# A change to a kernel

A Trainium2 kernel in raw Bass. Each change is traced through the code before it is run; then its result is given, and at the end why.

## The inputs

From the reference program:

~~~python
D_MODEL = 1024
BATCH = 1
SEQ = 256
DEPTH = 2
D_MIX = D_MODEL
CONV_CH = D_MIX // 4
CONV_WIDTH = 31
MLA_HEADS = 6
MLA_NOPE = 64
MLA_ROPE = 32
MLA_V = 64
MLA_Q_RANK = 256
MLA_KV_RANK = 128
DIFF_HEADS = 6
DIFF_HD = 32
DIFF_V = 2 * DIFF_HD
IN_COLS = 2 * CONV_CH + MLA_Q_RANK + MLA_KV_RANK + MLA_ROPE + 3 * DIFF_HEADS * DIFF_V
D_FF = 2816
N_EXPERTS = 8
TOP_K = 2
N_DENSE = (DEPTH + 1) // 2
N_MOE = DEPTH // 2
Q_BLOCK = 128
ROPE_THETA = 10000.0
RMS_EPS = 1e-6
LN_EPS = 1e-5
kernel_name = 'hybrid_conv_mla_diffattn_moe'
_drawn_inputs = setup_inputs
def setup_inputs(seed: int = 0) -> dict:
    key = jax.random.key(seed)
    ks = list(jax.random.split(key, 32))
    def nrm(shape, scale):
        return scale * jax.random.normal(ks.pop(), shape, jnp.float32)
    def gain(shape):
        return 1.0 + nrm(shape, 0.02)
    D, C, L = D_MODEL, CONV_CH, DEPTH
    return {
        'x': nrm((BATCH, SEQ, D), 1.0),
        'attn_norm': gain((L, D)),
        'w_in': nrm((L, D, IN_COLS), D ** -0.5),
        'b_glu': nrm((L, 2 * C), 0.02),
        'w_dw': nrm((L, CONV_WIDTH, C), CONV_WIDTH ** -0.5),
        'b_dw': nrm((L, C), 0.02),
        'conv_ln_g': gain((L, C)),
        'conv_ln_b': nrm((L, C), 0.02),
        'w_pw': nrm((L, C, C), C ** -0.5),
        'b_pw': nrm((L, C), 0.02),
        'q_norm': gain((L, MLA_Q_RANK)),
        'w_uq': nrm((L, MLA_Q_RANK, MLA_HEADS * (MLA_NOPE + MLA_ROPE)), MLA_Q_RANK ** -0.5),
        'kv_norm': gain((L, MLA_KV_RANK)),
        'w_ukv': nrm((L, MLA_KV_RANK, MLA_HEADS * (MLA_NOPE + MLA_V)), MLA_KV_RANK ** -0.5),
        'lambda_q1': nrm((L, DIFF_HD), 0.1),
        'lambda_k1': nrm((L, DIFF_HD), 0.1),
        'lambda_q2': nrm((L, DIFF_HD), 0.1),
        'lambda_k2': nrm((L, DIFF_HD), 0.1),
        'diff_subln': gain((L, DIFF_V)),
        'w_out': nrm((L, D_MIX, D), D_MIX ** -0.5),
        'ffn_norm': gain((L, D)),
        'w_gate_dense': nrm((N_DENSE, D, D_FF), D ** -0.5),
        'w_up_dense': nrm((N_DENSE, D, D_FF), D ** -0.5),
        'w_down_dense': nrm((N_DENSE, D_FF, D), D_FF ** -0.5),
        'w_router': nrm((N_MOE, D, N_EXPERTS), D ** -0.5),
        'w_gate_exp': nrm((N_MOE, N_EXPERTS, D, D_FF), D ** -0.5),
        'w_up_exp': nrm((N_MOE, N_EXPERTS, D, D_FF), D ** -0.5),
        'w_down_exp': nrm((N_MOE, N_EXPERTS, D_FF, D), D_FF ** -0.5),
        'final_norm': gain((D,)),
    }
def setup_inputs(seed=0):
    import zlib
    import numpy as np
    out = dict(_drawn_inputs(seed))
    spreads = {}
    factors = {'b_glu': 3.384,
     'conv_ln_g': 3.262,
     'conv_ln_b': 9.226,
     'q_norm': 8.0,
     'kv_norm': 7.732,
     'final_norm': 26.765,
     'b_pw': 6.217,
     'diff_subln': 4.838,
     'ffn_norm': 3.218}
    for name, (base, spread) in spreads.items():
        noise = np.random.default_rng([zlib.crc32(name.encode()), seed]).standard_normal(out[name].shape)
        drawn = base * np.exp(spread * noise) if base else spread * noise
        out[name] = __import__('jax').numpy.asarray(drawn.astype(out[name].dtype))
    for name, factor in factors.items():
        out[name] = (out[name] * factor).astype(out[name].dtype)
    return out
~~~

## The kernel

This version passes the check below. Parts that the changes do not touch are left out, as marked.

~~~python
import math
from contextlib import ExitStack
import numpy as np
import concourse.bass as bass
from concourse import mybir
ALU = mybir.AluOpType
ACT = mybir.ActivationFunctionType
AX = mybir.AxisListType
F32 = mybir.dt.float32
F32R = mybir.dt.float32r
I32 = mybir.dt.int32
U32 = mybir.dt.uint32
P = 128
D = 1024
T = 256
TT = T // P
KT = D // P
LAYERS = 2
# ... lines 19 to 26 left out
FF = 2816
NE = 8
# ... lines 29 to 38 left out
NIN = len(IN_PIECES)
NOUT = 4
FC = 256
NCH = FF // FC
NFF = 3 * NCH
PIECE = 2048
RAW_A, RAW_M, SPLIT = 4, 11, 3
NA = 2 * (NIN + NOUT) + NFF
DIRECT = (4, 5, 6, 7, 8)
NR = NA - LAYERS * len(DIRECT)
ITEMS_MAX = NE + 3
# ... lines 50 to 66 left out
CS_CENTRED = CS_TAPS + 1
CS_NORMED = CS_CENTRED + 1
CS = CS_NORMED + 3
# ... lines 70 to 75 stand in the diff
    order = [("G", 0), ("U", 0)]
    for c in range(1, NCH):
        order += [("G", c), ("U", c), ("D", c - 1)]
    return order + [("D", NCH - 1)]
ORDER = ff_order()
EW = 2 * FC
EC = (FF + EW - 1) // EW
def expert_width(c):
    return min(EW, FF - c * EW)
def expert_order():
    def up(kind, c):
        return [(kind, c, part) for part in range(expert_width(c) // FC)]
# ... lines 88 to 136 left out
def build(nc, a, out):
    with ExitStack() as ctx:
        region = [ctx]
        def sb(name, shape, dt=F32):
            return region[0].enter_context(nc.sbuf_tensor(name, shape, dt))
        def sem(name):
            return ctx.enter_context(nc.semaphore(name))
        bank = [ctx.enter_context(nc.psum_tensor(f"bank{i}", [P, 512], F32)) for i in range(8)]
# ... lines 145 to 158 left out
        half_neg = sb("half_neg", [P, 1])
# ... lines 160 to 162 left out
        upper_r = sb("upper_r", [P, P], F32R)
        ones_r = sb("ones_r", [P, P], F32R)
# ... lines 165 to 170 stand in the diff
        wq_nope = sb("wq_nope", [P, 2, HEADS, NOPE])
        wq_rope = sb("wq_rope", [P, 2, HEADS, ROPE])
# ... lines 173 to 178 left out
        dw_rows = sb("dw_rows", [LAYERS * TAPS, CONV])
        dw = sb("dw", [P, 2, LAYERS * TAPS])
        sub_g = sb("sub_g", [P, LAYERS])
        lam_in = sb("lam_in", [P, 4, LAYERS, HD])
# ... lines 183 to 187 left out
        region[0] = temps
# ... lines 189 to 214 left out
        region[0] = dense
# ... lines 216 to 221 left out
        dense.close()
        mixers.close()
        region[0] = ctx
        onehot = sb("onehot", [P, TT, P], F32R)
        onehot_t = sb("onehot_t", [P, TT, P], F32R)
        slot_i = sb("slot_i", [P, 1], U32)
# ... lines 228 to 235 stand in the diff
        idx = sb("idx", [P, TT, NE], U32)
        idf = sb("idf", [P, TT, NE])
        gap = sb("gap", [P, TT])
        e2 = sb("e2", [P, TT])
        w_top = sb("w_top", [P, 3, TT])
        oh = sb("oh", [P, 2, TT, NE])
# ... lines 242 to 250 left out
        rank = sb("rank", [P, NE])
        sel = sb("sel", [P, 3, NE])
        junk = sb("junk", [P, 15, NE])
        it_f = sb("it_f", [P, 4])
        it_i = sb("it_i", [P, 4], I32)
        pos_item = sb("pos_item", [P, TT, ITEMS_MAX + 1])
# ... lines 257 to 264 stand in the diff
        y_lo = hT_lo[:, 4:8, :].rearrange("p a b -> p (a b)")
        spare = xn[:].rearrange("p t d -> p (t d)")
# ... lines 267 to 269 left out
        xg = spare[:, 2 * EW:2 * EW + D]
# ... lines 271 to 291 left out
        piece_used = sem("piece_used")
# ... lines 293 to 305 left out
        mid_mm = sem("mid_mm")
# ... lines 307 to 333 left out
        x_upd = sem("x_upd")
# ... lines 335 to 352 left out
        yhi_done = sem("yhi_done")
        ylo_done = [sem(f"ylo_done{h}") for h in range(2)]
        scat_mm = [sem(f"scat_mm{q}") for q in range(4)]
# ... lines 356 to 360 left out
        rows_out = sem("rows_out")
        slot_mm = sem("slot_mm")
# ... lines 363 to 368 stand in the diff
        split_pieces = [n for n in range(NA) if n not in direct_pieces]
        def ring_no(n):
            return split_pieces.index(n) if n < NA else NR + n - NA
        def raw_slot(n):
            return raw_a[:, n % RAW_A, :], raw_in[n % RAW_A], 16 * (n // RAW_A + 1)
        trunk_uses = [len(range(s, NA, RAW_A)) if s < RAW_A else 0 for s in range(RAW_M)]
        def expert_slot(i, j):
            s = j % RAW_M
            tile = raw_a[:, s, :] if s < RAW_A else raw_m[:, s - RAW_A, :]
            return tile, raw_in[s], 16 * (trunk_uses[s] + j // RAW_M + 1) + i * (16 * NFF // RAW_M)
# ... lines 379 to 396 left out
        def expert_done(i, kind, c):
            return NA + E_ORDER.index((kind, c, expert_width(c) // FC - 1)) + 1 + i * NFF
# ... lines 399 to 410 left out
        def load_rows(eng, part):
# ... lines 412 to 418 left out
            for dst, src in moves[part]:
                eng.dma_start(dst, src).then_inc(early_in, 16)
        @block.sync
        def _(sp):
            for t in range(TT):
                sp.dma_start(x[:, t, :], a["x"][0, t * P:(t + 1) * P, :]).then_inc(x_in[t], 16)
            sp.dma_start(consts[:], a["table1"]).then_inc(early_in, 16)
            def load(n, src, view):
                if n >= RAW_A:
                    if n - RAW_A in direct_pieces:
                        sp.wait_ge(piece_used, n - RAW_A + 1)
                    else:
                        sp.wait_ge(lo_ready, ring_no(n - RAW_A) + 1)
                t, s, _ = raw_slot(n)
                sp.dma_start(view(t), src).then_inc(s, 16)
            def load_small(l):
                sp.dma_start(w_pw[:], a["w_pw"][l].rearrange("(k p) n -> p k n", p=P)).then_inc(small_in, 16)
                for c in range(2):
                    heads = a["w_uq"][l, c * P:(c + 1) * P, :].rearrange("p (h d) -> p h d", h=HEADS)
                    sp.dma_start(wq_nope[:, c], heads[:, :, 0:NOPE]).then_inc(small_in, 16)
                    sp.dma_start(wq_rope[:, c], heads[:, :, NOPE:QD]).then_inc(small_in, 16)
                heads = a["w_ukv"][l].rearrange("p (h d) -> p h d", h=HEADS)
                sp.dma_start(wk_nope[:], heads[:, :, 0:NOPE]).then_inc(small_in, 16)
                sp.dma_start(w_v[:], heads[:, :, NOPE:]).then_inc(small_in, 16)
            for l in range(LAYERS):
# ... lines 444 to 455 left out
                if l == 0:
                    sp.wait_ge(mid_mm, MID)
# ... lines 458 to 462 left out
            def expert_loads(e, i, first):
                for j, (kind, c, part) in enumerate(E_ORDER):
                    if first and j < RAW_A:
                        sp.wait_ge(lo_ready, ring_no(max(n for n in range(NA) if n % RAW_A == j)) + 1)
                    elif first and j < RAW_M:
                        sp.wait_ge(x_upd, 12)
                    else:
                        sp.wait_ge(lo_ready, NR + j - RAW_M + 1 + i * NFF)
                    t, s, _ = expert_slot(i, j)
                    one = bass.ds(e, 1)
                    if kind == "D":
                        f0 = c * EW + part * FC
                        src = a["w_down_exp"][0][one, f0:f0 + FC, :].rearrange("e (k p) n -> p (e k) n", p=P)
                    else:
                        w = a["w_gate_exp" if kind == "G" else "w_up_exp"][0]
                        rows = PIECE // expert_width(c) * P
# ... lines 479 to 485 stand in the diff
            n_items = sp.value_load(it_i[0:1, 0:1], min_val=NE, max_val=ITEMS_MAX)
            for j in range(3):
                e = sp.value_load(it_i[0:1, 1 + j:2 + j], min_val=0, max_val=NE - 1)
                with sp.If(n_items > NE + j):
                    expert_loads(e, NE + j, False)
            sp.wait_ge(xn_ready, TT * 2 * LAYERS + 1)
            sp.dma_start(out[0, 0:P, :], xn[:, 0, :]).then_inc(out_sent, 16)
            sp.wait_ge(out_sent, 16 * TT)
        @block.gpsimd
        def _(pool):
            nc.gpsimd.memset(ones[:], 1.0).then_inc(const_set, 1)
            nc.gpsimd.memset(half_neg[:], -0.5).then_inc(const_set, 1)
# ... lines 498 to 512 left out
            for m, name in enumerate(["lambda_q1", "lambda_k1", "lambda_q2", "lambda_k2"]):
                pool.dma_start(lam_in[:, m].rearrange("p l d -> p (l d)"),
                               a[name].rearrange("(o l) d -> o (l d)", o=1).broadcast_to([P, LAYERS * HD])
                               ).then_inc(params_in, 16)
            pool.dma_start(wr[:], a["w_router"][0].rearrange("(k p) e -> p k e", p=P)).then_inc(params_in, 16)
            for l in range(LAYERS):
                if l > 0:
                    norm_pow(2 * l)
                    pool.wait_ge(x_upd, 8)
                    zeros()
                pool.wait_ge(small_in, 16 * N_SMALL * (l + 1))
                half = ROPE // 2
# ... lines 525 to 530 stand in the diff
                norm_pow(2 * l + 1)
            pool.wait_ge(gfin_in, 16)
            pool.wait_ge(hT_mm, 16)
            for t in range(TT):
                nc.gpsimd.tensor_tensor(xn[:, t, :], xn[:, t, :], g_bc[:], ALU.mult).then_inc(h_rows, 1)
# ... lines 536 to 538 left out
            pool.dma_start(g_bc[:], a["final_norm"].rearrange("(o d) -> o d", o=1).broadcast_to([P, D])
                           ).then_inc(gfin_in, 16)
            def fetch(i, first=False):
                if not first:
                    pool.wait_ge(pad_done, i)
                pool.wait_ge(slot_ready, i + 1)
                nc.gpsimd.tensor_tensor(pool_pad[:], half_neg[:], half_neg[:], ALU.mult).then_inc(pad_done, 1)
                nc.gpsimd.indirect_dma_start(xg, None, rows_dram, bass.IndirectOffsetOnAxis(slot_i[:, 0:1], 0),
                                             bounds_check=T - 1, oob_is_err=False
                                             ).then_inc(xg_in, 16)
            pool.wait_ge(rows_out, 16 * TT)
            fetch(0, first=True)
            pool.wait_ge(items_ready, 1)
# ... lines 552 to 557 stand in the diff
        def head_of(k):
            return (k, k // 2) if k < HEADS else (2 * (5 - k // 2) + k % 2, 5 - k // 2)
        def hi_of(n):
# ... lines 561 to 564 left out
        def _(act):
            A = nc.scalar.activation
            def split(n):
# ... lines 568 to 570 left out
                if ring_no(n) >= SPLIT:
                    act.wait_ge(piece_used, split_pieces[ring_no(n) - SPLIT] + 1)
                A(hi_of(n)[:, 0:w], t[:, 0:w], ACT.Copy).then_inc(hi_ready, 1)
            def split_expert(i, j):
                t, s, v = expert_slot(i, j)
                act.wait_ge(s, v)
                act.wait_ge(piece_used, NA + j - SPLIT + 1 + i * NFF)
                A(hi_of(NA + j), t, ACT.Copy).then_inc(hi_ready, 1)
            def norm_squares(j, upd=None):
                for t in range(TT):
                    if upd is None:
                        act.wait_ge(x_in[t], 16)
                    else:
                        act.wait_ge(x_upd, upd + 2 * t + 2)
                    A(xn[:, t, :], x[:, t, :], ACT.Square, accum_out=ss[:, t:t + 1]).then_inc(sumsq, 1)
# ... lines 586 to 597 left out
            A(vecs[:], bank[4][:, 0:V_END], ACT.Copy).then_inc(setup_a, 1)
            act.wait_ge(setup_a, 1)
            for l in range(LAYERS):
# ... lines 601 to 610 left out
                if l == 0:
                    act.wait_ge(setup_t, 2)
                    A(dw[:], bank[7][:, 0:2 * LAYERS * TAPS].rearrange("p (c w) -> p c w", c=2),
                      ACT.Copy).then_inc(setup_a, 1)
# ... lines 615 to 618 left out
                def mid(g):
                    act.wait_ge(mid_mm, MID * l + g + 1)
                def mid_inc(ins):
                    ins.then_inc(mid_act, 1)
# ... lines 623 to 632 left out
                def copy_transposed(k):
# ... lines 634 to 636 left out
                    A(pt_sb[:, k % 2, :], bank[T_BANK[k % 2]][:, 0:3 * P], ACT.Copy).then_inc(pt_mla, 1)
# ... lines 638 to 642 left out
                for p in range(NIN):
# ... lines 644 to 666 left out
                    else:
                        src = b[:, 0:384].rearrange("p (t h d) -> p t h d", t=TT, h=3)
# ... lines 669 to 726 left out
                for k in range(SLOTS + 3):
# ... lines 728 to 747 left out
                    if k % 2 == 0 and 3 <= j < 6:
                        act.wait_ge(pv_mm, SLOTS * l + 2 * j + 2)
                        A(hT_hi[:, 2 + 5 - j, :], bank[O_BANK[j % 2]][:, 0:T], ACT.Copy).then_inc(cat_hi["mla"], 1)
# ... lines 751 to 786 left out
                if l == 0:
                    norm_evac(1, V_FFN)
                    for j, (kind, c) in enumerate(ORDER):
                        if j + 2 < NFF:
                            split(f0 + j + 2)
                        if kind == "G":
                            act.wait_ge(piece_used, dense_done("G", c))
                            for f in range(2):
                                A(d_g[:, f, :], bank[f][:, T:2 * T], ACT.Copy).then_inc(g_copied, 1)
                        if kind == "U":
                            act.wait_ge(piece_used, dense_done("U", c))
                            for f in range(2):
                                if c >= 1:
                                    act.wait_ge(prod_done, 2 * (c - 1) + f + 1)
                                A(d_u[:, f, :], bank[2 + f][:, T:2 * T], ACT.Copy).then_inc(u_copied, 1)
# ... lines 802 to 806 left out
                            for f in range(2):
                                act.wait_ge(prod_done, 2 * c + f + 1)
                                if c >= 2:
                                    act.wait_ge(piece_used, dense_done("D", c - 2))
                                A(d_hi[:, c % 2, f, :], d_prod[:, c % 2, f, :], ACT.Copy).then_inc(act_hi, 1)
# ... lines 812 to 814 left out
            A(lg_t[:], bank[4][0:2 * NE, 0:T], ACT.Copy).then_inc(logits_out, 1)
            for t in range(TT):
                act.wait_ge(h_rows, t + 1)
                A(ht_hi[:, t, :], xn[:, t, :], ACT.Copy).then_inc(ht_split, 1)
            act.wait_ge(route_v, RV_GAP)
            A(e2[:], gap[:], ACT.Exp).then_inc(route_a, 1)
            def first_gather_evac():
                for h in range(4):
                    act.wait_ge(gather_mm, h + 1)
                    part, b = (sel_hi, bank[6 + h]) if h < 2 else (sel_lo, bank[h - 2])
                    h0 = 4 * (h % 2)
                    A(part[:, h0:h0 + 4, :], b[:].rearrange("p (k s) -> p k s", k=4), ACT.Copy).then_inc(gathered, 1)
            def fetched_evac(i):
                for h in range(2):
                    act.wait_ge(gather_mm, 4 + 2 * i + h + 1)
# ... lines 830 to 835 stand in the diff
                    else:
                        with act.If(more):
                            split_expert(i, j + 2)
                    w = expert_width(c)
                    if kind == "G" and last_part(kind, c, part):
                        act.wait_ge(piece_used, expert_done(i, "G", c))
                        act.wait_ge(prod_done, GU0 + c + i * EC)
                        A(m_sg[:, 0:w], bank[0][:, 0:w], ACT.Silu).then_inc(sg_done, 1)
                    if kind == "U" and c == 2 and part == 0:
                        act.wait_ge(onehot_tmm, i + 1)
                        A(onehot_t[:], bank[6][:, 0:TT * P].rearrange("p (t s) -> p t s", t=TT),
                          ACT.Copy).then_inc(onehot_tdone, 1)
                    tc = transposed_after(kind, c, part)
                    if tc is not None:
                        act.wait_ge(act_t, tc + 1 + i * EC)
                        if tc >= 2:
                            act.wait_ge(piece_used, expert_done(i, "D", tc - 2))
                        nf = expert_width(tc) // P
                        A(m_hi[:, tc % 2, 0:nf, :], bank[2 + tc % 2][:, 0:nf * P].rearrange("p (f s) -> p f s", f=nf),
# ... lines 855 to 863 stand in the diff
            act.wait_ge(items_ready, 1)
# ... lines 865 to 871 stand in the diff
        def _(dve):
            V = nc.vector
            def split(n):
                w = trunk_width.get(n, PIECE)
                dve.wait_ge(hi_ready, ring_no(n) + 1)
                V.tensor_tensor(lo_of(n)[:, 0:w], raw_slot(n)[0][:, 0:w], hi_of(n)[:, 0:w].bitcast(F32),
                                ALU.subtract).then_inc(lo_ready, 1)
            def split_expert(i, j):
                dve.wait_ge(hi_ready, NR + j + 1 + i * NFF)
                V.tensor_tensor(lo_of(NA + j), expert_slot(i, j)[0], hi_of(NA + j).bitcast(F32),
                                ALU.subtract).then_inc(lo_ready, 1)
# ... lines 883 to 893 left out
            def update_and_norm(j, add):
                add(0)
                add(1)
                add(2)
                norm_ms(j, 0)
                add(3)
                norm_rows(j, 0)
                norm_ms(j, 1)
                norm_rows(j, 1)
            def norm_evac(j, g0):
                for k in range(KT):
                    dve.wait_ge(hThi_done, KT * j + 2 * (k // 2) + 2)
                    V.scalar_tensor_tensor(hT_lo[:, k, :], bank[k // 2][:, (k % 2) * T:(k % 2 + 1) * T],
                                           vecs[:, g0 + k:g0 + k + 1], hT_hi[:, k, :].bitcast(F32),
                                           ALU.mult, ALU.subtract).then_inc(hTlo_done, 1)
            def add_to_x(q, done, a, banks):
# ... lines 910 to 912 left out
                else:
                    dve.wait_ge(piece_used, done)
                V.tensor_tensor(x[:, t, n * 512:(n + 1) * 512], x[:, t, n * 512:(n + 1) * 512], banks[q][:],
                                ALU.add).then_inc(x_upd, 1)
# ... lines 917 to 922 left out
            V.tensor_scalar(neg_vecs[:], vecs[:], -1.0, None, ALU.mult).then_inc(setup_v, 1)
            for l in range(LAYERS):
# ... lines 925 to 929 left out
                def setup():
                    dve.wait_ge(params_in, 16 * N_PARAMS)
                    V.tensor_tensor(lam_prod[:], lam_in[:, 0:4:2], lam_in[:, 1:4:2], ALU.mult).then_inc(setup_v, 1)
                    dve.wait_ge(setup_v, 2)
                    V.tensor_reduce(lam_dot[:], lam_prod[:], AX.X, ALU.add).then_inc(setup_v, 1)
# ... lines 935 to 938 left out
                def setup_lambda():
# ... lines 940 to 942 left out
                    V.tensor_tensor(neg_lam[:], lam_exp[:, 1], lam_exp[:, 0], ALU.subtract).then_inc(setup_v, 1)
                    dve.wait_ge(setup_v, SETUP_V - LAYERS)
                    for m in range(LAYERS):
                        li = 0.8 - 0.6 * math.exp(-0.3 * m)
                        V.tensor_scalar(neg_lam[:, m:m + 1], neg_lam[:, m:m + 1], -li, None, ALU.add).then_inc(setup_v, 1)
# ... lines 948 to 1123 left out
                if l == 0:
                    norm_evac(1, V_FFN)
                    split(f0 + 1)
                    for j, (kind, c) in enumerate(ORDER):
# ... lines 1128 to 1134 left out
                        if kind == "U":
# ... lines 1136 to 1146 left out
                            for f in range(2):
                                dve.wait_ge(act_hi, 2 * c + f + 1)
                                V.tensor_tensor(d_lo[:, c % 2, f, :], d_prod[:, c % 2, f, :],
                                                d_hi[:, c % 2, f, :].bitcast(F32), ALU.subtract).then_inc(act_lo, 1)
# ... lines 1151 to 1159 left out
            def step(ins, wait=True):
                rv[0] += 1
                ins.then_inc(route_v, 1)
# ... lines 1163 to 1170 left out
            step(V.tensor_tensor(gap[:], m8[:, :, 1], m8[:, :, 0], ALU.subtract), wait=False)
# ... lines 1172 to 1182 left out
            step(V.tensor_scalar(less1[:], chosen[:].bitcast(F32), -1.0, None, ALU.add), wait=False)
            step(V.memset(pos_item[:], -1.0), wait=False)
# ... lines 1185 to 1209 left out
            step(V.tensor_tensor(g_item[:, :, 0:NE], gw[:, 0], gw[:, 1], ALU.add), wait=False)
            step(V.tensor_scalar(over[:], cnt[:], float(P), None, ALU.is_gt))
            step(V.tensor_tensor_scan(incl[:], ones[:, 0:NE], over[:], 0.0, ALU.mult, ALU.add))
            step(V.tensor_scalar(pos_hi[:], pos_item[:, :, 0:NE], -float(P), None, ALU.add), wait=False)
            step(V.tensor_tensor(rank[:], incl[:], over[:], ALU.subtract))
            for j in range(3):
                step(V.scalar_tensor_tensor(sel[:, j, :], rank[:], float(j), over[:], ALU.is_equal, ALU.mult),
                     wait=False)
            step(V.tensor_scalar(it_f[:, 0:1], incl[:, NE - 1:NE], float(NE), None, ALU.add))
            m = 0
            for j in range(3):
                for t in range(TT):
                    for src, dst in ((pos_hi, pos_item), (g_item, g_item)):
                        step(V.tensor_tensor_reduce(junk[:, m, :], sel[:, j, :], src[:, t, 0:NE], 1.0, 0.0, ALU.mult,
                                                    ALU.add, dst[:, t, NE + j:NE + j + 1]), wait=False)
                        m += 1
                step(V.tensor_tensor_reduce(junk[:, m, :], sel[:, j, :], iota[:, 0:NE], 1.0, 0.0, ALU.mult, ALU.add,
                                            it_f[:, 1 + j:2 + j]), wait=False)
# ... lines 1228 to 1237 stand in the diff
            def item(i, more, first=False):
                for j, (kind, c, part) in enumerate(E_ORDER):
                    if j + 2 < NFF or more is True:
                        split_expert(i, j + 2)
                    else:
                        with dve.If(more):
                            split_expert(i, j + 2)
                    w = expert_width(c)
                    if kind == "U" and last_part(kind, c, part):
                        dve.wait_ge(sg_done, GU0 + c + 1 + i * EC)
                        dve.wait_ge(piece_used, expert_done(i, "U", c))
                        dve.wait_ge(act_t, c + i * EC)
                        V.tensor_tensor(m_prod[:, 0:w], bank[1][:, 0:w], m_sg[:, 0:w], ALU.mult).then_inc(prod_done, 1)
                    tc = transposed_after(kind, c, part)
                    if tc is not None:
                        nf = expert_width(tc) // P
                        dve.wait_ge(act_hi, GU0 + tc + 1 + i * EC)
                        V.tensor_tensor(m_lo[:, tc % 2, 0:nf, :],
                                        bank[2 + tc % 2][:, 0:nf * P].rearrange("p (f s) -> p f s", f=nf),
                                        m_hi[:, tc % 2, 0:nf, :].bitcast(F32), ALU.subtract).then_inc(act_lo, 1)
                    if tc == EC - 1:
                        for h in range(2):
                            dve.wait_ge(gathered, 4 + 2 * i + h + 1)
                            V.tensor_tensor(sel_lo[:, 4 * h:4 * h + 4, :],
# ... lines 1262 to 1273 stand in the diff
                        make_onehot(i + 1)
                        dve.wait_ge(route_v, rv[0] + 1 + i)
# ... lines 1276 to 1291 stand in the diff
            def mm3(o, lh, ll, rh, rl, start, stop):
                M(o, lh, rh, start=start, stop=False)
# ... lines 1294 to 1307 left out
            for l in range(LAYERS):
# ... lines 1309 to 1323 left out
                def project(p):
# ... lines 1325 to 1357 left out
                    r.then_inc(piece_used, 1)
# ... lines 1359 to 1488 left out
                for k in range(SLOTS + 1):
# ... lines 1490 to 1513 left out
                    if k == 5:
# ... lines 1515 to 1517 left out
                        r.then_inc(mid_mm, 1)
# ... lines 1519 to 1521 left out
                if l == 0:
                    f0 = n0 + NIN + NOUT
                    for j, (kind, c) in enumerate(ORDER):
# ... lines 1525 to 1527 left out
                        if kind == "D":
# ... lines 1529 to 1540 left out
                            r.then_inc(piece_used, 1)
                        else:
                            if c >= 1:
                                pe.wait_ge(g_summed if kind == "G" else u_summed, 2 * c)
# ... lines 1545 to 1554 left out
                            r.then_inc(piece_used, 1)
# ... lines 1556 to 1573 left out
            def first_gather():
                pe.wait_ge(onehot_done, 3)
                for src, b0, parts_done in ((ht_hi, 6, ht_split), (ht_lo, 0, ht_lo_done)):
                    pe.wait_ge(parts_done, TT)
                    for h in range(2):
                        for kk in range(4):
                            k = 4 * h + kk
                            for t in range(TT):
                                r = M(bank[b0 + h][:, kk * P:(kk + 1) * P], src[:, t, k * P:(k + 1) * P],
# ... lines 1583 to 1589 left out
            def fetched_transposes(i):
                pe.wait_ge(xg_in, 16 * (i + 1))
                for h in range(2):
                    for kk in range(4):
# ... lines 1594 to 1605 stand in the diff
                  ).then_inc(scat_mm[q], 1)
            def transpose_act(i, c):
                pe.wait_ge(prod_done, GU0 + c + 1 + i * EC)
                pe.wait_ge(act_lo, GU0 + c - 1 + i * EC)
# ... lines 1610 to 1612 left out
            def item(i, first=False):
                for j, (kind, c, part) in enumerate(E_ORDER):
                    pe.wait_ge(lo_ready, NR + j + 1 + i * NFF)
                    w = expert_width(c)
                    wh, wl = expert_view(hi_of(NA + j), kind, c), expert_view(lo_of(NA + j), kind, c)
                    if kind == "D":
                        if c == EC - 2 and part == 1:
                            transpose_act(i, EC - 1)
# ... lines 1621 to 1626 stand in the diff
                                r = mm3(bank[4 + n][:], m_hi[:, c % 2, ff, :], m_lo[:, c % 2, ff, :],
                                        wh[:, f, n * 512:(n + 1) * 512], wl[:, f, n * 512:(n + 1) * 512],
                                        c == 0 and ff == 0, c == EC - 1 and f == 1)
                    else:
                        if part == 0 and c >= 1:
                            if kind == "G":
                                pe.wait_ge(sg_done, GU0 + c + i * EC)
                            else:
                                pe.wait_ge(prod_done, GU0 + c + i * EC)
                        o = bank[0 if kind == "G" else 1][:, 0:w]
                        for kk in range(PIECE // w):
                            k = part * (PIECE // w) + kk
                            if kind == "G" and c == 0 and k % 4 == 0:
                                if first:
                                    pe.wait_ge(gathered, 3 + k // 4)
                                else:
                                    pe.wait_ge(gathered_lo, k // 4 - 1 + 2 * i)
                            r = mm3(o, sel_hi[:, k, :], sel_lo[:, k, :], wh[:, kk, :], wl[:, kk, :],
                                    k == 0, k == KT - 1)
# ... lines 1646 to 1658 stand in the diff
            first_gather()
            item(0, first=True)
            pe.wait_ge(items_ready, 1)
            n_items = pe.value_load(it_i[0:1, 0:1], min_val=NE, max_val=ITEMS_MAX)
# ... lines 1663 to 1669 stand in the diff
def kernel(**inputs):
    import concourse.bacc as bacc
    from concourse.bass_utils import run_bass_kernel_spmd as run
# ... lines 1673 to 1675 left out
    a = {name: nc.dram_tensor(f"in_{name}", v.shape, F32, kind="ExternalInput").ap() for name, v in arrays.items()}
    out = nc.dram_tensor("out", (1, T, D), F32, kind="ExternalOutput").ap()
    build(nc, a, out)
    r = run(nc, [{f"in_{name}": v for name, v in arrays.items()}], core_ids=[0])
    return r.results[0]["out"]
~~~

## The check

Each version is built for the chip and then run in the instruction-level simulator with its race detector on. The run must end, and the outputs must be finite and agree with the reference within bounds. A version can fail by a data race, a semaphore race, a deadlock, NaN or inf, wrong values, a read of memory that it has not written, or a refusal by the build. The simulator fills memory that was never written with NaN and refuses most reads of bytes that still belong to an earlier tile.

## Change 1, to the kernel above

~~~diff
--- before.py
+++ after.py
@@ -70,6 +70,8 @@
 RV_GAP, RV_CHOSEN = 5, 13
 GU0 = 2 * NCH
 XU0 = 12
+Y_OUT = 17
+N_CODES = 19
 CR = 3 * HEADS
 SETUP_V = 5 + 2 * LAYERS
 def ff_order():
@@ -165,6 +167,7 @@
         wr_parts = sb("wr_parts", [P, KT, 2, NE], F32R)
         tok_r = sb("tok_r", [P, TT, 2], F32R)
         rows_dram = nc.dram_tensor("rows_dram", (T, D), F32, kind="Internal").ap()
+        y_dram = nc.dram_tensor("y_dram", (ITEMS_MAX * P, D), F32, kind="Internal").ap()
         mixers = ExitStack()
         region[0] = mixers
         w_pw = sb("w_pw", [P, 2, CONV])
@@ -228,8 +231,6 @@
         pool_pad = sb("pool_pad", [P, 1])
         g_bc = sb("g_bc", [P, D])
         raw_m = sb("raw_m", [P, RAW_M - RAW_A, PIECE])
-        ht_hi = sb("ht_hi", [P, TT, D], F32R)
-        ht_lo = sb("ht_lo", [P, TT, D], F32R)
         lg_t = sb("lg_t", [2 * NE, T])
         lg = sb("lg", [P, TT, NE])
         m8 = sb("m8", [P, TT, NE])
@@ -257,8 +258,26 @@
         g_item = sb("g_item", [P, TT, ITEMS_MAX + 1])
         p_col = sb("p_col", [P, TT])
         g_col = sb("g_col", [P, TT])
+        c_junk = sb("c_junk", [P, 8, NE])
+        c_pos = sb("c_pos", [P, TT, 2])
+        c_rank = sb("c_rank", [P, TT, 2])
+        c_over = sb("c_over", [P, TT, 2])
+        c_row = sb("c_row", [P, TT, 2])
+        c_keep = sb("c_keep", [P, TT, 2])
+        c_gate = sb("c_gate", [P, TT, 2])
+        c_end = sb("c_end", [P, 1])
+        slot_pad = sb("slot_pad", [P, 1])
+        c_idx = sb("c_idx", [P, TT * 2], U32)
         m_hi = sb("m_hi", [P, 2, 4, P], F32R)
         m_lo = sb("m_lo", [P, 2, 4, P], F32R)
+        rows_split = ExitStack()
+        region[0] = rows_split
+        ht_hi = sb("ht_hi", [P, TT, D], F32R)
+        ht_lo = sb("ht_lo", [P, TT, D], F32R)
+        rows_split.close()
+        region[0] = ctx
+        y_f = sb("y_f", [P, D])
+        y_rows = sb("y_rows", [P, 3, D])
         sel_hi = hT_hi[:, 0:4, :].rearrange("p a b -> p (a b)").rearrange("p (k s) -> p k s", k=KT)
         sel_lo = hT_lo[:, 0:4, :].rearrange("p a b -> p (a b)").rearrange("p (k s) -> p k s", k=KT)
         y_hi = hT_hi[:, 4:8, :].rearrange("p a b -> p (a b)")
@@ -363,6 +382,13 @@
         slot_ready = sem("slot_ready")
         xg_in = sem("xg_in")
         pad_done = sem("pad_done")
+        yf_done = sem("yf_done")
+        y_sent = sem("y_sent")
+        y_init = sem("y_init")
+        codes = sem("codes")
+        y_rows_in = [sem(f"y_rows_in{b}") for b in range(3)]
+        x_rows = sem("x_rows")
+        y_scaled = sem("y_scaled")
         gathered_lo = sem("gathered_lo")
         block = ctx.enter_context(nc.Block())
         direct_pieces = {LAYER_PIECE0[l] + p for l in range(LAYERS) for p in DIRECT}
@@ -479,7 +505,12 @@
                         src = w[one, part * rows:(part + 1) * rows, c * EW:c * EW + expert_width(c)
                                 ].rearrange("e (k p) n -> p (e k) n", p=P)
                     sp.dma_start(expert_view(t, kind, c), src).then_inc(s, 16)
+                    if not first and j == Y_OUT:
+                        sp.wait_ge(yf_done, 2 * i)
+                        sp.dma_start(y_dram.rearrange("(i p) d -> i p d", p=P)[bass.ds(i - 1, 1), :, :]
+                                     .rearrange("o p d -> p (o d)"), y_f[:]).then_inc(y_sent, 16)
             expert_loads(0, 0, True)
+            sp.wait_ge(y_init, 16)
             with sp.Fori(1, NE) as i:
                 expert_loads(i, i, False)
             sp.wait_ge(items_ready, 1)
@@ -525,6 +556,10 @@
                 for m in range(2):
                     nc.gpsimd.tensor_copy(wq_swap[:, :, :, m * half:(m + 1) * half],
                                           wq_rope[:, :, :, (1 - m) * half:(2 - m) * half]).then_inc(w_swapped, 1)
+                if l == 0:
+                    pool.wait_ge(mid_mm, 9)
+                    pool.dma_start(y_dram[(NE - 1) * P:ITEMS_MAX * P, :], a["w_out"][0][0:(ITEMS_MAX - NE + 1) * P, :]
+                                   ).then_inc(y_init, 16)
                 if l == LAYERS - 1:
                     pool.wait_ge(mid_mm, MID * l + 6)
                     pool.dma_start(g_bc[:], a["ffn_norm"][l:l + 1, :].broadcast_to([P, D])).then_inc(gfin_in, 16)
@@ -552,6 +587,33 @@
             n_items = pool.value_load(it_i[0:1, 0:1], min_val=NE, max_val=ITEMS_MAX)
             with pool.Fori(1, n_items) as i:
                 fetch(i)
+            pool.wait_ge(codes, N_CODES)
+            pool.wait_ge(y_sent, n_items * 16)
+            pool.wait_ge(pad_done, n_items)
+            nc.gpsimd.tensor_tensor(pool_pad[:], half_neg[:], half_neg[:], ALU.mult).then_inc(pad_done, 1)
+            def fetch_rows(n):
+                c = TT * (n % 2) + n // 2
+                if n >= 3:
+                    pool.wait_ge(x_rows, n - 2)
+                nc.gpsimd.indirect_dma_start(y_rows[:, n % 3, :], None, y_dram,
+                                             bass.IndirectOffsetOnAxis(c_idx[:, c:c + 1], 0),
+                                             bounds_check=ITEMS_MAX * P - 1, oob_is_err=False
+                                             ).then_inc(y_rows_in[n % 3], 16)
+            def add_rows(n):
+                t, m = n % 2, n // 2
+                pool.wait_ge(y_rows_in[n % 3], 16 * (n // 3 + 1))
+                nc.gpsimd.tensor_scalar(y_rows[:, n % 3, :], y_rows[:, n % 3, :], c_gate[:, t, m:m + 1], None, ALU.mult
+                                        ).then_inc(y_scaled, 1)
+                pool.wait_ge(y_scaled, n + 1)
+                if n >= 2:
+                    pool.wait_ge(x_rows, n - 1)
+                nc.gpsimd.tensor_tensor(x[:, t, :], x[:, t, :], y_rows[:, n % 3, :], ALU.add).then_inc(x_rows, 1)
+            for n in range(3):
+                fetch_rows(n)
+            add_rows(0)
+            fetch_rows(3)
+            for n in range(1, 4):
+                add_rows(n)
             norm_pow(2 * LAYERS)
         def units_of(k):
             return [2 * k, 2 * k + 1] if k < HEADS else [HEADS + k]
@@ -830,6 +892,11 @@
                     A(sel_hi[:, 4 * h:4 * h + 4, :], bank[6 + h][:].rearrange("p (k s) -> p k s", k=4),
                       ACT.Copy).then_inc(gathered, 1)
             def item(i, more):
+                if more is not True:
+                    act.wait_ge(piece_used, NA + i * NFF)
+                    act.wait_ge(y_sent, i * 16)
+                    for h in range(2):
+                        A(y_f[:, h * 512:(h + 1) * 512], bank[4 + h][:], ACT.Copy).then_inc(yf_done, 1)
                 for j, (kind, c, part) in enumerate(E_ORDER):
                     if j + 2 < NFF or more is True:
                         split_expert(i, j + 2)
@@ -855,9 +922,7 @@
                           ACT.Copy).then_inc(act_hi, 1)
                     if tc == EC - 1:
                         fetched_evac(i)
-                act.wait_ge(piece_used, expert_done(i, "D", EC - 1))
-                for h in range(2):
-                    A(y_hi[:, h * 512:(h + 1) * 512], bank[4 + h][:], ACT.Copy).then_inc(yhi_done, 1)
+            A(slot_pad[:], half_neg[:], ACT.Copy).then_inc(y_sent, 16)
             first_gather_evac()
             act.wait_ge(rows_out, 16 * TT)
             item(0, True)
@@ -865,7 +930,10 @@
             n_items = act.value_load(it_i[0:1, 0:1], min_val=NE, max_val=ITEMS_MAX)
             with act.Fori(1, n_items) as i:
                 item(i, i < n_items - 1)
-            norm_squares(2 * LAYERS, n_items * 4 + (XU0 - 4))
+            act.wait_ge(piece_used, n_items * NFF + NA)
+            for h in range(2):
+                A(y_hi[:, h * 512:(h + 1) * 512], bank[4 + h][:], ACT.Copy).then_inc(yhi_done, 1)
+            norm_squares(2 * LAYERS, XU0)
             act.wait_ge(xn_ready, TT * (2 * LAYERS + 1))
             act.dma_start(out[0, P:2 * P, :], xn[:, 1, :]).then_inc(out_sent, 16)
         @block.vector
@@ -1228,10 +1296,44 @@
                 m += 1
             dve.wait_ge(route_v, rv[0])
             V.tensor_copy(it_i[:], it_f[:]).then_inc(items_ready, 1)
-            def scatter_add(items, q):
+            cd = [0]
+            def code(ins):
+                cd[0] += 1
+                ins.then_inc(codes, 1)
+            def code_step(n):
+                if n < 8:
+                    t, m, ranks = n // 2 % 2, n % 2, n >= 4
+                    src, dst = (rank[:], c_rank) if ranks else (pos_item[:, t, 0:NE], c_pos)
+                    return code(V.tensor_tensor_reduce(c_junk[:, n, :], oh[:, m, t, :], src, 1.0, 0.0, ALU.mult, ALU.add,
+                                                       dst[:, t, m:m + 1]))
+                dve.wait_ge(codes, cd[0])
+                chosen_e = idf[:, :, 0:2]
+                if n == 8:
+                    code(V.tensor_scalar(c_over[:], c_pos[:], float(P), None, ALU.is_ge))
+                elif n == 9:
+                    code(V.tensor_tensor(c_rank[:], c_rank[:], chosen_e, ALU.subtract))
+                elif n == 10:
+                    code(V.tensor_scalar(c_rank[:], c_rank[:], float(NE - 1), float(P), ALU.add, ALU.mult))
+                elif n == 11:
+                    code(V.tensor_tensor(c_rank[:], c_rank[:], c_over[:], ALU.mult))
+                elif n == 12:
+                    code(V.scalar_tensor_tensor(c_row[:], chosen_e, float(P), c_pos[:], ALU.mult, ALU.add))
+                elif n == 13:
+                    code(V.tensor_tensor(c_row[:], c_row[:], c_rank[:], ALU.add))
+                elif n == 14:
+                    code(V.tensor_scalar(c_end[:], it_f[:, 0:1], -1.0, float(P), ALU.add, ALU.mult))
+                elif n == 15:
+                    code(V.tensor_scalar(c_keep[:], c_row[:], c_end[:, 0:1], None, ALU.is_lt))
+                elif n == 16:
+                    code(V.tensor_tensor(c_row[:], c_row[:], c_keep[:], ALU.mult))
+                elif n == 17:
+                    code(V.tensor_copy(c_idx[:], c_row[:].rearrange("p t m -> p (t m)")))
+                elif n == 18:
+                    code(V.tensor_tensor(c_gate[:], c_keep[:], w_top[:, 0:2, :].rearrange("p m t -> p t m"), ALU.mult))
+            def scatter_add(q):
                 t, n = q // 2, q % 2
-                dve.wait_ge(scat_mm[q], items)
-                dve.wait_ge(x_upd, XU0 - 7 + q + 4 * items)
+                dve.wait_ge(scat_mm[q], 1)
+                dve.wait_ge(x_rows, TT * 2)
                 xs = x[:, t, n * 512:(n + 1) * 512]
                 V.scalar_tensor_tensor(xs, bank[6 + q % 2][:], g_col[:, t:t + 1], xs, ALU.mult, ALU.add
                                        ).then_inc(x_upd, 1)
@@ -1262,12 +1364,10 @@
                                             bank[6 + h][:].rearrange("p (k s) -> p k s", k=4),
                                             sel_hi[:, 4 * h:4 * h + 4, :].bitcast(F32), ALU.subtract
                                             ).then_inc(gathered_lo, 1)
-                    if not first and c <= 1 and kind == ("U", "G")[c] and part == 0:
-                        scatter_add(i, 2 * c)
-                        scatter_add(i, 2 * c + 1)
+                    if first and 2 <= j < 2 + N_CODES:
+                        code_step(j - 2)
                     if kind == "D" and c == 2 and part == 0:
                         dve.wait_ge(onehot_tmm, i + 1)
-                        dve.wait_ge(x_upd, XU0 + 4 * i)
                         V.tensor_copy(g_col[:], g_item[:, :, bass.ds(i, 1)].rearrange("p t o -> p (t o)")
                                       ).then_inc(route_v, 1)
                         dve.wait_ge(onehot_done, 3 + 3 * i)
@@ -1276,16 +1376,16 @@
                     if kind == "U" and c == 4 and part == 0:
                         dve.wait_ge(slot_mm, i + 1)
                         V.tensor_copy(slot_i[:], bank[7][:, 0:1]).then_inc(slot_ready, 1)
-                for h in range(2):
-                    dve.wait_ge(yhi_done, 2 * i + 1 + h)
-                    V.tensor_tensor(y_lo[:, h * 512:(h + 1) * 512], bank[4 + h][:],
-                                    y_hi[:, h * 512:(h + 1) * 512].bitcast(F32), ALU.subtract).then_inc(ylo_done[h], 1)
             item(0, True, first=True)
             n_items = dve.value_load(it_i[0:1, 0:1], min_val=NE, max_val=ITEMS_MAX)
             with dve.Fori(1, n_items) as i:
                 item(i, i < n_items - 1)
+            for h in range(2):
+                dve.wait_ge(yhi_done, 1 + h)
+                V.tensor_tensor(y_lo[:, h * 512:(h + 1) * 512], bank[4 + h][:],
+                                y_hi[:, h * 512:(h + 1) * 512].bitcast(F32), ALU.subtract).then_inc(ylo_done[h], 1)
             dve.wait_ge(gfin_in, 32)
-            update_and_norm(2 * LAYERS, lambda q: scatter_add(n_items, q))
+            update_and_norm(2 * LAYERS, scatter_add)
         @block.tensor
         def _(pe):
             M = nc.tensor.matmul
@@ -1594,12 +1694,12 @@
                         k = 4 * h + kk
                         r = nc.tensor.transpose(bank[6 + h][:, kk * P:(kk + 1) * P], xg[:, k * P:(k + 1) * P], ident)
                     r.then_inc(gather_mm, 1)
-            def scatter(items, q):
+            def scatter(q):
                 t, n = q // 2, q % 2
                 if q < 2:
-                    pe.wait_ge(ylo_done[n], items)
+                    pe.wait_ge(ylo_done[n], 1)
                 else:
-                    pe.wait_ge(x_upd, XU0 + q - 5 + 4 * items)
+                    pe.wait_ge(x_upd, XU0 + q - 1)
                 b = bank[6 + q % 2]
                 M(b[:], onehot_t[:, t, :], y_hi[:, n * 512:(n + 1) * 512], start=True, stop=False)
                 M(b[:], onehot_t[:, t, :], y_lo[:, n * 512:(n + 1) * 512], start=False, stop=True
@@ -1621,6 +1721,8 @@
                             pe.wait_ge(onehot_tdone, i + 1)
                             fetched_transposes(i)
                         pe.wait_ge(act_lo, GU0 + c + 1 + i * EC)
+                        if not first and c == 0 and part == 0:
+                            pe.wait_ge(yf_done, i * 2)
                         for f in range(2):
                             for n in range(2):
                                 ff = 2 * part + f
@@ -1646,13 +1748,9 @@
                     r.then_inc(piece_used, 1)
                     if kind == "G" and c >= 1 and last_part(kind, c, part):
                         transpose_act(i, c - 1)
-                    if not first and c <= 1 and kind == ("U", "G")[c] and part == 0:
-                        scatter(i, 2 * c)
-                        scatter(i, 2 * c + 1)
                     if kind == "G" and c == 4 and part == 0:
                         slots_of(i)
                     if kind == "U" and c == 2 and part == 0:
-                        pe.wait_ge(x_upd, XU0 + 4 * i)
                         for t in range(TT):
                             r = nc.tensor.transpose(bank[6][:, t * P:(t + 1) * P], onehot[:, t, :].bitcast(F32), ident)
                         r.then_inc(onehot_tmm, 1)
@@ -1663,7 +1761,7 @@
             with pe.Fori(1, n_items) as i:
                 item(i)
             for q in range(4):
-                scatter(n_items, q)
+                scatter(q)
 _INS = ["x", "attn_norm", "w_in", "b_glu", "w_dw", "b_dw", "conv_ln_g", "conv_ln_b", "w_pw", "b_pw", "q_norm", "w_uq",
         "kv_norm", "w_ukv", "lambda_q1", "lambda_k1", "lambda_q2", "lambda_k2", "diff_subln", "w_out", "ffn_norm",
         "w_gate_dense", "w_up_dense", "w_down_dense", "w_router", "w_gate_exp", "w_up_exp", "w_down_exp", "final_norm"]
~~~

### Trace

1. Hunks in order.
- Constants: `Y_OUT = 17`, `N_CODES = 19`.
- DRAM `y_dram` (1408 x 1024).
- `ht_hi`/`ht_lo` move into `rows_split`, closed before `y_f` and `y_rows`. Small `c_*` tiles and `slot_pad` are added.
- Semaphores `yf_done`, `y_sent`, `y_init`, `codes`, `y_rows_in[3]`, `x_rows`, `y_scaled`.
- SP: waits `y_init`, and stores `y_f` at load 17 of each item from 1.
- Pool: `y_init` DMA in layer 0. After the fetch loop, four indirect row fetches, scaled and added to `x`.
- ACT: evacuates banks 4/5 to `y_f` at the start of items >= 1. A pad adds 16 to `y_sent`, and `y_hi` is written only at the end.
- DVE: 19 code steps in item 0. `scatter_add` and `y_lo` run only at the end, and the `x_upd` wait before `g_col` is gone.
- PE: scatter only at the end, a `yf_done` wait before bank 4/5 writes, and the `x_upd` wait before the bank 6 transposes is gone.

2. Aliasing. `ht_hi` and `ht_lo` are 8 KiB each; `y_f` (4) plus `y_rows` (12) fill the same 16 KiB. The last reader of ht is PE in `first_gather`. ACT writes `y_f` after `act.wait_ge(piece_used, NA + i * NFF)` with i=1, meaning all of item 0 on PE, issued after `first_gather`, and matmuls complete in order. DVE's read of `ht_hi` for `ht_lo` precedes `ht_lo_done`, on which PE waited. Pool writes `y_rows` after `y_sent`, which follows `yf_done`. The new small tiles grow the space by well under 1 KiB. The small tiles that shift down are written in routing, after the layer-1 mixers. No early write to them is printed.

3. `y_sent` counts. The pad gives 16. ACT item 1 waits for 16, then writes `yf_done` 1, 2. SP at j=17 of item 1 waits for 2 and the DMA takes `y_sent` to 32. Item 2 waits for 32. Middle trip 5: wait 80 = pad + DMAs 1..4. Last trip with n_items=9 is i=8: wait 128, then a DMA to 144. Pool waits 9*16=144. Only one DMA is in flight per value, since ACT writes `y_f` again only after the full count. Can the pad and a DMA both meet the 16? DMA 1 needs `yf_done` 2, which ACT produces after passing 16, so no.
The Trainium skill's DMA page asks for one dedicated semaphore that is 0 at first DMA use, and its overview says compute semaphores step by 1. The pad makes it 16 at first use, through an ACT instruction adding 16. Nothing printed shows the builder or simulator enforcing that; it stays as a risk, while the counts are exact.

4. Can SP's new wait deadlock? At item i, j=17, SP waits `yf_done >= 2i`. ACT gives it at the start of item i, after PE ends item i-1. All item i-1 loads were issued earlier by SP, so PE can end. Pieces 0 and 1 of item i were split at j=31, 32 of item i-1. ACT's wait on `y_sent` 16i needs SP to have passed j=17 of item i-1, which happened before load 32 of that item. Items 8..10 go through `expert_loads(e, NE + j, False)` with the same store, giving n_items-1 DMAs in all. It closes.

5. Banks 4/5. ACT reads them at the start of item i. PE's first write there is D, c=0, part 0, behind `pe.wait_ge(yf_done, i * 2)`. PE needs ACT for that, and ACT is past item i-1. At the end ACT reads after `n_items * NFF + NA`, with no further PE write. DVE reads bank 4 after `yhi_done` 1 while ACT reads bank 5: different banks.

6. Banks 6/7 without the removed waits. Item 0: bank 6 was evacuated as `gathered` 1, and G c=0 waits for 3 and 4. Item i >= 1: G c=0 waits `gathered_lo` 2i-1 and 2i, DVE's reads after ACT's. Hence the onehot transposes at U c=2 write a drained bank 6. ACT copies it, and `onehot_tdone` precedes `fetched_transposes`. Bank 7: `slots_of` at G c=4, DVE copies to `slot_i`, and `xg_in` depends on that. Final `scatter`: q=0,1 wait `ylo_done`, issued after DVE's last `gathered_lo` operations on its FIFO queue. q=2 waits `x_upd` 13, add 0 having read bank 6; q=3 waits 14. These are correct.

7. `g_col`: the only reader is now the final `scatter_add` on the same engine, and `dve.wait_ge(route_v, rv[0] + 1 + i)` follows each write. `onehot_t` is likewise read only at the end.

8. Code values. n=0..3: `c_pos[t,m]`; n=4..7: `c_rank`. All are after `route_v`, `rv[0]`. For pos < 128: row = 128e + pos. For pos >= 128: row = 128e + pos + (rank-e+7)*128 = 128(rank+8) + (pos-128), item NE+rank. `c_end` = 128(n_items-1). Rows of the last item get keep 0, row 0 and gate 0, and that item is added by `scatter` with its `g_item`. Each contribution counts once. At most 3 experts exceed 128 of 512 assignments, so row <= 1407. Every dependent step waits on `codes` = `cd[0]`. j=2..20 holds all 19, and pool waits 19. `c_idx` column 2t+m matches `c = TT * (n % 2) + n // 2`. Gates use `w_top[:, 0:2, :]`; the lines filling it are left out, so that planes 0 and 1 are the two normalised weights is not confirmed.

9. `y_dram` contents. Items 0..n_items-2 fill rows below `c_end`. Init fills rows 896..1407 from 512 rows of `w_out`, sizes equal and finite. SP waits `y_init` before any store, so overlap with items 7+ is ordered, and pool's gather is ordered through `y_sent`. The store view `(i-1)` gives [128, 1024], the same shape as `y_f`. At no row is memory unwritten.

10. Pool's sequence. `pad_done` reaches n_items from the fetches, then the extra pad. Fetch 0,1,2 go to slots 0,1,2. Add 0: `y_rows_in[0]` 16, scale, `y_scaled` 1, add, `x_rows` 1. Fetch 3 to slot 0 waits `x_rows` 1. Adds 1, 2 (wait `x_rows` 1 for x[:,0]) and 3 (wait 32 on slot 0, and `x_rows` 2). DVE then waits `x_rows` 4 before `x`. All operands are SBUF, legal for Pool; `c_gate` is a [P,1] fp32 pointer. Earlier `x` writers ended at `x_upd` 12, before the hidden norm that fed pool's `xn`.

11. Final norm. `x_upd` goes 13..16; ACT waits 14 and 16 with `upd = XU0`. The `xn` it overwrites holds `xg`; the last prefetch was awaited by PE in `fetched_transposes`, whose evacuations come first.

12. `pool.wait_ge(mid_mm, 9)` in layer 0: is MID at least 9? The definition is left out; layer 1 uses MID*l+6. Below 9, the pool would stall before `norm_pow(1)`. The printed lines do not decide it.

13. Weighing: no printed line yields a fault. Remaining risks are the 16-step ACT increment on a DMA semaphore, the value of MID, and the plane order of `w_top`. The riskiest new access is `y_f` over `ht_hi`, closed by `act.wait_ge(piece_used, NA + i * NFF)`. The forecast is a pass.

Verdict before the run: it passes the check (chance of passing: 77 in 100).

### Result

The version passed the check. It also gave the right result on a Trainium2 chip.

## Why change 1 passed

A near version failed with a semaphore race:

~~~text
SemaphoreRace: Pool (I-1103) waits for semaphore $206 y_rows_in >= 16, which can be met by Pool (I-1095) (incremented it to 16) and also by Pool (I-1101) (incremented it to 48): on hardware the wait may pass after either.
~~~

From that version to this one:

~~~diff
--- before.py
+++ after.py
@@ -387,5 +387,5 @@
         y_init = sem("y_init")
         codes = sem("codes")
-        y_rows_in = sem("y_rows_in")
+        y_rows_in = [sem(f"y_rows_in{b}") for b in range(3)]
         x_rows = sem("x_rows")
         y_scaled = sem("y_scaled")
@@ -599,8 +599,8 @@
                                              bass.IndirectOffsetOnAxis(c_idx[:, c:c + 1], 0),
                                              bounds_check=ITEMS_MAX * P - 1, oob_is_err=False
-                                             ).then_inc(y_rows_in, 16)
+                                             ).then_inc(y_rows_in[n % 3], 16)
             def add_rows(n):
                 t, m = n % 2, n // 2
-                pool.wait_ge(y_rows_in, 16 * (n + 1))
+                pool.wait_ge(y_rows_in[n % 3], 16 * (n // 3 + 1))
                 nc.gpsimd.tensor_scalar(y_rows[:, n % 3, :], y_rows[:, n % 3, :], c_gate[:, t, m:m + 1], None, ALU.mult
                                         ).then_inc(y_scaled, 1)
~~~

The easiest place to break is Pool's combine at the end. `for n in range(3): fetch_rows(n)` puts three indirect fetches in flight before `add_rows(0)` reads the first tile.

In the near version all of them increment one `y_rows_in`. The message says the wait for 16 "can be met by" I-1095, which took it to 16, and also by I-1101, which took it to 48. These are likely fetches 0 and 2, with I-1103 the first wait. The DMA page gives the chip-side rule: a DMA's 16 comes from engines that finish independently. Increments of later DMAs can therefore fill the count before the first has landed, so it asks for one semaphore per in-flight slot.

This version uses `y_rows_in[n % 3]` with `16 * (n // 3 + 1)`. Fetches 0, 1 and 2 have semaphores of their own, each awaited at 16. Only slot 0 is used twice. Fetch 3 is issued after `pool.wait_ge(x_rows, n - 2)`, that is `x_rows` 1, which the add of n=0 raises. That add follows the wait for 16, so fetch 3 cannot meet it, and 32 needs both fetches. The same wait protects the `y_rows` slot from being overwritten early.

`y_sent` may stay shared: each store is issued only after ACT has waited for the previous full count.

The trace in hindsight. The forecast was right. Step 10 decided it: it gave the waits 16 and 32 on slot 0, and put fetch 3 behind `x_rows` 1. It did not spell out the waits of 16 on slots 1 and 2. It did not ask whether another fetch could meet those waits, the question the near version fails; step 3 asked it only for `y_sent`.

The result settles three doubts. The ACT instruction that adds 16 to `y_sent` was accepted by the build and simulator, and the chip run gave the right result. `pool.wait_ge(mid_mm, 9)` in step 12 does not hang. The order of the `w_top` planes in step 8 fits the reference. Steps 8 and 12 rested on left-out lines.

To carry over. When a change keeps several DMAs in flight towards rotating buffers, check for each wait which other DMA issued before it raises the same semaphore. Give each slot its own semaphore, and see that a slot's next DMA is ordered after the wait on its previous one, or after the increments that this wait counts.
